# A change to a kernel

A Trainium2 kernel in Tile. Each change is traced through the code before it is run; then its result is given, and at the end why.

## The inputs

From the reference program:

~~~python
D_MODEL = 2048
BATCH = 1
SEQ = 256
DEPTH = 1
N_HEADS = 16
N_KV_HEADS = 4
HEAD_DIM = 128
ROPE_DIM = HEAD_DIM // 4
ROPE_THETA = 500000.0
IDX_HEADS = 16
IDX_DIM = 64
IDX_ROPE_DIM = IDX_DIM // 4
TOPK_MAX = 256
Q_BLOCK = 128
D_INNER = 2 * D_MODEL
SSM_HEAD_DIM = 64
SSM_HEADS = D_INNER // SSM_HEAD_DIM
SSM_GROUPS = 8
SSM_STATE = 128
CONV_WIDTH = 4
CHUNK = 128
CONV_CH = D_INNER + 2 * SSM_GROUPS * SSM_STATE
D_FF = 5504
LN_EPS = 1e-5
RMS_EPS = 1e-5
DEEPNORM_ALPHA = (2 * DEPTH) ** 0.25
DEEPNORM_BETA = (8 * DEPTH) ** -0.25
IN_WIDTHS = (N_HEADS * HEAD_DIM, N_KV_HEADS * HEAD_DIM, N_KV_HEADS * HEAD_DIM,
             IDX_HEADS * IDX_DIM, IDX_DIM, IDX_HEADS,
             D_INNER, CONV_CH, SSM_HEADS, 2 * D_MODEL)
W_IN_TOTAL = sum(IN_WIDTHS)
kernel_name = "hybrid_dsa_mamba2_macaron_deepnorm"
_first_inputs = setup_inputs
~~~

The reference program's inputs, by name, type and shape:

~~~text
x: float32 [1, 256, 2048]
ln1_g: float32 [1, 2048]
ln1_b: float32 [1, 2048]
ffn1_w_gu: float32 [1, 2048, 11008]
ffn1_w_down: float32 [1, 5504, 2048]
w_in: float32 [1, 2048, 18576]
conv_w: float32 [1, 4, 6144]
conv_b: float32 [1, 6144]
dt_bias: float32 [1, 64]
A_log: float32 [1, 64]
D_skip: float32 [1, 64]
ssm_norm_w: float32 [1, 4096]
w_o_attn: float32 [1, 2048, 2048]
w_o_ssm: float32 [1, 4096, 2048]
w_out: float32 [1, 2048, 2048]
ln2_g: float32 [1, 2048]
ln2_b: float32 [1, 2048]
ffn2_w_gu: float32 [1, 2048, 11008]
ffn2_w_down: float32 [1, 5504, 2048]
ln3_g: float32 [1, 2048]
ln3_b: float32 [1, 2048]
~~~

## The kernel

This version passes the check below. Parts that the changes do not touch are left out, as marked.

~~~python
import math
from contextlib import ExitStack
import numpy as np
import concourse.bass as bass
import concourse.tile as tile
from concourse import mybir
from concourse._compat import with_exitstack
F32 = mybir.dt.float32
FR = mybir.dt.float32r
I32 = mybir.dt.int32
AF = mybir.ActivationFunctionType
ALU = mybir.AluOpType
AX = mybir.AxisListType
P = 128
S = 256
NT = 2
D = 2048
DC = D // P
DFF = 5504
FC = DFF // P
DI = 4096
G = 8
NH = 64
N_HEADS = 16
N_KV = 4
IDX_HEADS = 16
N_TOP = 64
ALPHA = 2.0 ** 0.25
LN_EPS = 1e-5
RMS_EPS = 1e-5
NEG_CAUSAL = -2.0e38
NEG_TAKEN = -3.0e38
MASKED = -1.0e30
CHUNK = 2048
PIECE = 1024
TAIL = 3
HEAD = 4
LAST = 7
Q0, K0, V0, QI0, KI0, WI0 = 0, 2048, 2560, 3072, 4096, 4160
Z0 = 4176
XS0 = Z0 + DI
B0 = XS0 + DI
C0 = B0 + 1024
DT0 = C0 + 1024
GA0 = DT0 + NH
GS0 = GA0 + D
def _r(a, n):
    return np.arange(a, a + n)
def _gu_cols():
    out = []
    for b in range(0, DFF, 256):
        n = min(256, DFF - b)
        out.append(np.concatenate([_r(b, n), _r(DFF + b, n)]))
    return out
def _plain_cols(n, step=512):
    return [_r(b, step) for b in range(0, n, step)]
def _normed_cols():
    return _plain_cols(D)[:-1] + [_r(D - 512, 256), _r(D - 256, 256)]
def _in_cols():
    att = np.concatenate([_r(QI0, 512), _r(KI0, 64), _r(WI0, 16), _r(DT0, 64), _r(QI0 + 512, 512), _r(K0, 512),
                          _r(V0, 512), _r(Q0, 2048)])
    cuts = [0, 512, 912] + [912 + 512 * i for i in range(1, 7)] + [4240]
    blocks = {"att": [att[a:b] for a, b in zip(cuts[:-1], cuts[1:])]}
    blocks["ga"] = [_r(GA0 + c, 512) for c in range(0, D, 512)]
    blocks["gs"] = [_r(GS0 + c, 512) for c in range(0, D, 512)]
    ssd = []
    for g in range(G):
        ssd.append(np.concatenate([_r(B0 + 128 * g, 128), _r(C0 + 128 * g, 128)]))
        ssd.append(_r(XS0 + 512 * g, 512))
        ssd.append(_r(Z0 + 512 * g, 512))
    blocks["ssd"] = ssd
    return blocks
IN_ORDER = ("att", "ga", "ssd", "gs")
def _chunks(nk, n, lead=False):
    pk = PIECE // n
    ck = CHUNK // n // pk * pk
    out, k = [], 0
    while k < nk:
        c = min(ck // 2 if lead and k < ck else ck, nk - k)
        out.append((k, c))
        k += c
    return out
def _offsets(cols, nk):
    offs, at = [], 0
    for c in cols:
        offs.append((at, nk, len(c)))
        at += nk * len(c) * P
    return offs
class Gemm:
    def __init__(self, w, off, nk, n, act, done, name, start=None, lead=False):
        self.w, self.off, self.nk, self.n, self.act, self.done, self.name = w, off, nk, n, act, done, name
        self.start, self.lead = start, lead
@with_exitstack
def hybrid_layer(ctx: ExitStack, tc: tile.TileContext, A, out):
    nc = tc.nc
    consts = ctx.enter_context(tc.tile_pool(name="consts", bufs=1))
    slots = ctx.enter_context(tc.tile_pool(name="slots", bufs=8))
    rawp = ctx.enter_context(tc.tile_pool(name="rawp", bufs=3))
    splitp = ctx.enter_context(tc.tile_pool(name="splitp", bufs=4))
    tmp = ctx.enter_context(tc.tile_pool(name="tmp", bufs=1))
    psg = ctx.enter_context(tc.tile_pool(name="psg", bufs=4, space=bass.MemoryType.PSUM))
    psa = ctx.enter_context(tc.tile_pool(name="psa", bufs=4, space=bass.MemoryType.PSUM))
    dram = ctx.enter_context(tc.tile_pool(name="dram", bufs=1, space=bass.MemoryType.DRAM))
    ctx.enter_context(tc.manual_schedule())
    uid = [0]
    def nm(s):
        uid[0] += 1
        return f"{s}_{uid[0]}"
    def slot(shape, dt=F32, name="slot"):
        return slots.tile(shape, dt, name=nm(name), tag="slot")
    def unit(i, shape=(P, 512), dt=F32):
        return tmp.tile(list(shape), dt, name=nm(f"u{i}"), tag=f"u{i}")
    def aux(shape=(P, 512)):
        return psa.tile(list(shape), F32, name=nm("aux"), tag="aux")
    cst = consts.tile([P, 384], F32, name="cst")
    par = consts.tile([P, 336], F32, name="par")
    rows = consts.tile([P, 192], F32, name="rows")
# ... lines 118 to 127 left out
    def step():
        for ch in (fast, slow):
            while ch:
                try:
                    next(ch[0])
                    break
                except StopIteration:
                    ch.pop(0)
        for g in list(side):
            try:
                next(g)
            except StopIteration:
                side.remove(g)
    def drain(ch):
        while ch:
            for _ in ch[0]:
                pass
            ch.pop(0)
    def load(i, cut=0):
        pc = pieces[i]
        job, ck = pc["job"], pc["chunk"]
        if ck and "raw" not in pc:
            w = ck * job.n
            raw = pc["raw"] = rawp.tile([P, CHUNK], F32, name=nm("raw"), tag="raw")
            for a in range(0, w, cut or w):
                b = min(w, a + (cut or w))
                nc.sync.dma_start(raw[:, a:b], bass.AP(tensor=job.w.tensor,
                                                       offset=job.w.offset + job.off + pc["k0"] * job.n * P + a,
                                                       ap=[[w, P], [1, b - a]]))
    def high(i, cut=0):
# ... lines 158 to 164 left out
        hi = pc["at"][0] if "at" in pc else splitp.tile([P, PIECE], FR, name=nm("hi"), tag="hi")
        pc["hi"] = hi[:, :nk * n].rearrange("p (k n) -> p k n", n=n)
        for b in range(0, nk * n, cut or nk * n):
            c = slice(b, b + (cut or nk * n))
            nc.scalar.copy(hi[:, c], pc["src"][:, c])
    def low_(i, eng=None, cut=0):
        pc = pieces[i]
        n, nk = pc["job"].n, pc["nk"]
        lo = pc["at"][1] if "at" in pc else splitp.tile([P, PIECE], FR, name=nm("lo"), tag="lo")
        pc["lo"] = lo[:, :nk * n].rearrange("p (k n) -> p k n", n=n)
        src = pc["src"].rearrange("p (k n) -> p k n", n=n)
        for k in range(0, nk, cut or nk):
            ks = slice(k, k + (cut or nk))
            (eng or nc.vector).tensor_sub(pc["lo"][:, ks], src[:, ks], pc["hi"][:, ks].bitcast(F32))
    def split_to(ih, il):
        ih, il = min(len(pieces) - 1, ih), min(len(pieces) - 1, il)
        while state["hi"] <= ih or state["lo"] <= il:
            if state["hi"] <= ih:
                high(state["hi"])
                state["hi"] += 1
            if state["lo"] <= il and state["lo"] < state["hi"]:
                low_(state["lo"])
                state["lo"] += 1
    def add_job(job):
        pk = PIECE // job.n
        job.first = len(pieces)
        for c0, cn in _chunks(job.nk, job.n, job.lead):
            for k0 in range(c0, c0 + cn, pk):
                pieces.append(dict(job=job, k0=k0, nk=min(pk, c0 + cn - k0), chunk=cn if k0 == c0 else 0))
        job.count = len(pieces) - job.first
    def begin(j):
        j.ps = [psg.tile([P, 512], F32, name=nm("ps"), tag="ps") for _ in range(NT)]
        if j.start:
            fast.append(j.start())
# ... lines 199 to 211 left out
    def run_pieces(j, a, b):
        for i in range(j.first + a, j.first + b):
            split_to(i + 3, i + 2)
            step()
            mm(i, range(NT))
    def run(jobs_, skip=0):
        for j in jobs_:
            if not skip:
                begin(j)
            run_pieces(j, skip, j.count)
            skip = 0
            j.done(j.ps)
    eps = consts.tile([P, 1], F32, name="eps")
    nc.gpsimd.memset(eps, LN_EPS)
    def root_table():
        d = tmp.tile([P, 1], F32, name=nm("dummy"), tag="dummy")
        nc.scalar.activation(d, eps, AF.Sqrt)
    def ln_gather(stats, t):
        w = tmp.tile([P, 8], F32, name=nm("ve"), tag="ve", bufs=2)
        nc.vector.bn_aggr(w[:, 0:2], stats[:, t])
        nc.scalar.activation(w[:, 5:6], w[:, 1:2], AF.Sqrt, bias=eps)
        return w
    def ln_rest(w):
        mv, var, y, nmr, sd, a = w[:, 0:2], w[:, 2:3], w[:, 3:4], w[:, 4:5], w[:, 5:6], w[:, 6:7]
        nc.vector.tensor_scalar(var, mv[:, 1:2], LN_EPS, None, op0=ALU.add)
        nc.vector.reciprocal(y, sd)
        nc.vector.scalar_tensor_tensor(a, y, var, y, op0=ALU.mult, op1=ALU.mult)
        nc.vector.tensor_scalar(a, a, -0.5, 1.5, op0=ALU.mult, op1=ALU.add)
        nc.vector.tensor_mul(y, y, a)
        nc.vector.scalar_tensor_tensor(nmr, mv[:, 0:1], -1.0, y, op0=ALU.mult, op1=ALU.mult)
        return y, nmr
    def ln_stats(stats, t):
        return ln_rest(ln_gather(stats, t))
    def boundary(jl, jn, fin, which, scratch):
# ... lines 246 to 249 left out
        for i in range(HEAD):
            pieces[n + i]["at"] = [h[:, i] for h in heads]
        y, stats = fin["y"], fin["stats"]
        new, rs = {}, {}
        def norm(t, a, b, eng):
            yc = y[:, t, a * P:b * P]
            if eng is nc.scalar:
                nc.scalar.activation(yc, yc, AF.Identity, bias=rs[t][1], scale=rs[t][0])
            else:
                eng.tensor_scalar(yc, yc, rs[t][0], rs[t][1], op0=ALU.mult, op1=ALU.add)
        def turn(c, t):
            pt = [aux((P, 2, P)) for _ in range(2)]
            for k in range(4):
                nc.tensor.transpose(pt[k // 2][:, k % 2], y[:, t, (4 * c + k) * P:(4 * c + k + 1) * P], ident)
            f = unit(t + 2 * (c % 2), (P, 4, P))
            hi, lo = (v[:, 4 * c:4 * c + 4, t * P:(t + 1) * P] for v in (new["hi"], new["lo"]))
            def affine(k, eng):
                kc = 4 * c + k
                g, b = lnp[:, 2 * which, kc:kc + 1], lnp[:, 2 * which + 1, kc:kc + 1]
                if eng is nc.scalar:
                    nc.scalar.activation(f[:, k], pt[k // 2][:, k % 2], AF.Identity, bias=b, scale=g)
                else:
                    eng.tensor_scalar(f[:, k], pt[k // 2][:, k % 2], g, b, op0=ALU.mult, op1=ALU.add)
            def high_(k):
                nc.scalar.copy(hi[:, k], f[:, k])
            def rest_(k, eng):
                eng.tensor_sub(lo[:, k], f[:, k], hi[:, k].bitcast(F32))
            return affine, high_, rest_
        def turn_all(c, t, eng, low_eng):
            affine, high_, rest_ = turn(c, t)
            for k in range(4):
                affine(k, eng)
            high_(slice(0, 4))
            rest_(slice(0, 4), low_eng)
        for i in range(n - TAIL, n):
            mm(i, [0])
# ... lines 286 to 352 left out
        def rest():
            turn_all(3, 0, nc.vector, nc.gpsimd)
            turn_all(3, 1, nc.vector, nc.gpsimd)
            yield
        fast.append(rest())
        def store():
# ... lines 359 to 369 left out
            for t in range(NT):
                for cb in range(4):
                    cs = slice(cb * 512, (cb + 1) * 512)
                    nc.gpsimd.tensor_mul(y[:, t, cs], y[:, t, cs], gb[:, 0, cs])
                    yield
# ... lines 375 to 379 left out
    def with_norm(j, cb, res, fin):
        c0 = _normed_cols()[cb][0]
        cs = slice(c0, c0 + j.n)
        def load(c):
            w = len(_normed_cols()[c])
            at = _normed_cols()[c][0]
            fin["r", c] = [unit(4 + 2 * (c % 2) + t, (P, w)) for t in range(NT)]
            for t in range(NT):
                nc.scalar.dma_start(fin["r", c][t], res[t * P:(t + 1) * P, at:at + w])
        def start():
            if cb == 0:
                root_table()
                fin["y"] = slot([P, NT, D], F32, "y")
                fin["stats"] = tmp.tile([P, NT, 5, 6], F32, name=nm("stats"), tag="stats")
                load(0)
            if cb < len(_normed_cols()) - 1:
                load(cb + 1)
            yield
        def evac(t):
            yt = fin["y"][:, t, cs]
            nc.vector.scalar_tensor_tensor(yt, fin["r", cb][t], ALPHA, j.ps[t][:, :j.n], op0=ALU.mult, op1=ALU.add)
            nc.vector.bn_stats(fin["stats"][:, t, cb, :], yt)
        def done(ps):
            def work():
                for t in range(NT):
                    evac(t)
                    yield
            fast.append(work())
        j.start, j.evac, j.done = start, evac, done
        return j
    def ffn(wgu, wdn, get_act, res):
        ht = {}
        fin = {}
        def h_tiles(q):
            if q not in ht:
                nk = min(16, FC - 16 * q)
                ht[q] = (slot([P, nk, S], FR, "h_hi"), slot([P, nk, S], FR, "h_lo"))
            return ht[q]
        def gu_done(b, w):
            def f(ps):
                nf = w // P
                def work():
                    hs = [unit(t, (P, 256)) for t in range(NT)]
                    for t in range(NT):
                        nc.scalar.activation(hs[t][:, :w], ps[t][:, :w], AF.Silu)
                    yield
                    for t in range(NT):
                        nc.vector.scalar_tensor_tensor(hs[t][:, :w], hs[t][:, :w], 0.5, ps[t][:, w:2 * w],
                                                       op0=ALU.mult, op1=ALU.mult)
                    yield
                    pt = aux((P, 2, S))
                    for ff in range(nf):
                        for t in range(NT):
                            nc.tensor.transpose(pt[:, ff, t * P:(t + 1) * P], hs[t][:, ff * P:(ff + 1) * P], ident)
                    kc = 2 * b
                    hi, lo = h_tiles(kc // 16)
                    k_ = slice(kc % 16, kc % 16 + nf)
                    nc.scalar.copy(hi[:, k_], pt[:, :nf])
                    yield
                    nc.vector.tensor_sub(lo[:, k_], pt[:, :nf], hi[:, k_].bitcast(F32))
                fast.append(work())
            return f
        def h_act(kc):
            hi, lo = ht[kc // 16]
            return hi[:, kc % 16], lo[:, kc % 16]
# ... lines 445 to 451 left out
    def get_act(kc):
        return act["hi"][:, kc], act["lo"][:, kc]
    mx = {}
    sm = {n: consts.tile(sh, F32, name="sm_" + n) for n, sh in dict(
        wi=[P, NT, IDX_HEADS], dt=[P, NT, NH], a=[P, NT, NH], wx=[P, NH], ea=[P, NH], dh=[P, NH], na=[P, NT, NH]).items()}
    ATT_SEGS = [
# ... lines 458 to 467 left out
    def tables():
        at = slot([P, 320], F32, "tables")
        nc.scalar.dma_start(at, A["cst"][:, 384:704])
        mx["low"] = at[:, 0:128]
        mx["rope_q"] = at[:, 128:256].rearrange("p (t k r) -> p t k r", t=2, k=2)
        mx["rope_i"] = at[:, 256:320].rearrange("p (t k r) -> p t k r", t=2, k=2)
        yield
    def rope(ev, t, off, nh, hd):
        rot = hd // 4
        r = rot // 2
        tab = mx["rope_q" if hd == 128 else "rope_i"]
        u = unit(2, (P, 2, 256))
        xv = ev[:, off:off + nh * hd].rearrange("p (h d) -> p h d", d=hd)
        a = u[:, 0, :nh * rot].rearrange("p (h d) -> p h d", d=rot)
        b = u[:, 1, :nh * rot].rearrange("p (h d) -> p h d", d=rot)
# ... lines 483 to 487 left out
    WIDTH = {"ki": 64, "wi": 16, "dt": 64, "qi": 64, "q": 128, "k": 128, "v": 128}
    def att_done(b):
        segs = ATT_SEGS[b]
        def first():
            mx["qT"] = slot([P, N_HEADS, S], F32, "qT")
            kv = slot([P, 4096], F32, "kv")
            mx["kT"] = kv[:, 0:1024].rearrange("p (h s) -> p h s", s=S)
            mx["V"] = kv[:, 1024:2048].rearrange("p (t d) -> p t d", t=NT)
            mx["qiT"] = kv[:, 2048:4096].rearrange("p (h s) -> p h s", s=S)
            mx["kiT"] = tmp.tile([P, S], F32, name=nm("kiT"), tag="k1")
        def work(ps):
            evs = []
            spans = [(off, off + nh * WIDTH[k]) for k, _, nh, off in segs if k != "v"]
            c0, c1 = min(x[0] for x in spans), max(x[1] for x in spans)
            for t in range(NT):
                ev = unit(t)
                evs.append(ev)
                nc.scalar.copy(ev[:, c0:c1], ps[t][:, c0:c1])
                for k, h0, nh, off in segs:
                    if k == "v":
                        nc.scalar.copy(mx["V"][:, t, h0 * P:(h0 + nh) * P], ps[t][:, off:off + nh * P])
                    elif k == "wi":
                        nc.vector.tensor_copy(sm["wi"][:, t], ps[t][:, off:off + 16])
                    elif k == "dt":
                        nc.vector.tensor_add(sm["dt"][:, t], ps[t][:, off:off + 64], rows[:, 0:64])
                    elif k == "ki":
                        rope(ev, t, off, 1, 64)
                    else:
                        rope(ev, t, off, nh, 64 if k == "qi" else 128)
            if b == 1:
                slow.append(dt_work())
            yield
            yield
            for k, h0, nh, off in segs:
                if k == "ki":
                    u = unit(2, (P, NT, 128))
                    for t in range(NT):
                        nc.vector.tensor_copy(u[:, t].rearrange("p (r d) -> p r d", r=2),
                                              evs[t][:, None, off:off + 64].to_broadcast([P, 2, 64]))
                    yield
                    pt = aux((P, S))
                    for t in range(NT):
                        nc.tensor.transpose(pt[:, t * P:(t + 1) * P], u[:, t], ident)
                    nc.scalar.copy(mx["kiT"], pt)
                    yield
                elif k in ("q", "k", "qi"):
                    dst = mx[k + "T"]
                    h, ncol = (h0 // 2, nh // 2) if k == "qi" else (h0, nh)
                    for c in range(0, ncol, 2):
                        pt = aux((P, 2, S))
                        for i in range(2):
                            for t in range(NT):
                                nc.tensor.transpose(pt[:, i, t * P:(t + 1) * P],
                                                    evs[t][:, off + (c + i) * P:off + (c + i + 1) * P], ident)
                        nc.scalar.copy(dst[:, h + c:h + c + 2], pt)
                        yield
            if b == 2:
                slow.append(indexer())
            if b == 5:
                slow.append(attention())
        def f(ps):
            if b == 0:
                first()
            fast.append(work(ps))
        return f
    def dt_work():
        w = unit(6, (P, 4, 2 * NH))
        x_ = sm["dt"].rearrange("p t h -> p (t h)")
        e, s, s2, acc = (w[:, i] for i in range(4))
# ... lines 557 to 581 left out
        nc.tensor.matmul(pa[:, 2], tri[:, 127:128].to_broadcast([P, P]), dta[:, 0], start=True, stop=True)
        nc.scalar.copy(sm["a"], pa[:, 0:2])
        nc.scalar.mul(sm["na"], pa[:, 0:2], -1.0)
        nc.vector.tensor_sub(sm["wx"], pa[:, 2], sm["a"][:, 0])
# ... lines 586 to 592 left out
        for t in range(NT):
            nc.tensor.transpose(pt[:NH, t], sm["a"][:, t], ident)
        at = unit(6, (P, NT, P))
        nc.scalar.copy(at[:NH], pt[:NH])
        yield
        nc.scalar.dma_start(adr.rearrange("t h l -> h t l"), at[:NH])
    def indexer():
        sc = mx["sc"] = unit(4, (P, NT, S))
        am = mx["am"] = unit(5, (P, NT, S))
        low = mx["low"]
        for t in range(NT):
            nk = (t + 1) * P
            nh = 512 // nk
            for h0 in range(0, IDX_HEADS, 2 * nh):
                lgs = [aux((P, nh, nk)) for _ in range(2)]
                for j in range(nh):
                    for o in range(2):
                        hp = slice(64 * o, 64 * o + 64)
                        nc.tensor.matmul(lgs[o][:, j], mx["qiT"][hp, h0 // 2 + j, t * P:(t + 1) * P],
                                         mx["kiT"][hp, :nk], start=True, stop=True)
                rs = [unit((3, 6)[o], (P, nh, nk)) for o in range(2)]
                for o in range(2):
                    nc.scalar.activation(rs[o], lgs[o], AF.Relu, scale=64 ** -0.5 * IDX_HEADS ** -0.5)
                yield
                for o in range(2):
                    for j in range(nh):
                        h = h0 + 2 * j + o
                        w = sm["wi"][:, t, h:h + 1]
                        if h == 0:
                            nc.vector.tensor_scalar(sc[:, t, :nk], rs[o][:, j], w, None, op0=ALU.mult)
                        else:
                            nc.vector.scalar_tensor_tensor(sc[:, t, :nk], rs[o][:, j], w, sc[:, t, :nk],
                                                           op0=ALU.mult, op1=ALU.add)
                    if o == 0:
                        yield
            dg = slice(t * P, nk)
            row = sc[:, t, :nk]
            fill = unit(6, (P, P))
            nc.vector.tensor_scalar(fill, low, -1.0, -NEG_CAUSAL, op0=ALU.add, op1=ALU.mult)
            nc.vector.tensor_mul(sc[:, t, dg], sc[:, t, dg], low)
            nc.vector.tensor_add(sc[:, t, dg], sc[:, t, dg], fill)
            yield
            for i in range(N_TOP // 8):
                m8 = tmp.tile([P, 8], F32, name=nm("m8"), tag="m8", bufs=2)
# ... lines 637 to 644 left out
    def attention():
        mx["at_hi"] = slot([P, N_HEADS, S], FR, "at_hi")
        mx["at_lo"] = slot([P, N_HEADS, S], FR, "at_lo")
        todo = [(kv, t) for kv in range(N_KV) for t in range(NT)]
        live, n = [], 0
        while todo or live:
            if todo and n % 5 == 0:
                live.append(attend(*todo.pop(0)))
            n += 1
            for u in list(live):
                try:
                    next(u)
                except StopIteration:
                    live.remove(u)
            yield
    def attend(kv, t):
        scale = P ** -0.5
        nk = (t + 1) * P
        nh = 512 // nk
        ts_ = slice(t * P, nk)
        st = tmp.tile([P, 3, 4], F32, name=nm("st"), tag="st", bufs=2)
        pr, sps = [], []
# ... lines 667 to 672 left out
        for j0, sp in sps:
            p_ = unit(6 + j0 // 2, (P, nh, nk))
            nc.vector.tensor_add(p_, sp, mx["am"][:, t, None, :nk].to_broadcast([P, nh, nk]))
            nc.vector.tensor_reduce(st[:, 0, j0:j0 + nh], p_, axis=AX.X, op=ALU.max)
            pr += [p_[:, j] for j in range(nh)]
            if j0 + nh < 4:
                yield
        nc.vector.tensor_scalar(st[:, 0], st[:, 0], -scale, None, op0=ALU.mult)
        yield
        for j in range(4):
            nc.scalar.activation(pr[j], pr[j], AF.Exp, bias=st[:, 0, j:j + 1], scale=scale,
                                 accum_out=st[:, 1, j:j + 1])
        yield
        nc.vector.reciprocal(st[:, 2], st[:, 1])
        for j in range(4):
            nc.vector.tensor_scalar(pr[j], pr[j], st[:, 2, j:j + 1], None, op0=ALU.mult)
        yield
        pv, pend = None, []
        for c in range(t + 1):
            pt = aux((P, 4, P))
            for j in range(4):
                nc.tensor.transpose(pt[:, j], pr[j][:, c * P:(c + 1) * P], ident)
            pT = unit(4 - c, (P, 4, P))
            nc.scalar.copy(pT, pt)
            pend.append(pT)
            if c:
                pv = aux((P, 4, P))
                nc.tensor.matmul(pv, mx["V"][:, 0, kv * P:(kv + 1) * P], pend[0], start=True, stop=False)
            yield
        if pv is None:
            pv = aux((P, 4, P))
        nc.tensor.matmul(pv, mx["V"][:, t, kv * P:(kv + 1) * P], pend[t], start=t == 0, stop=True)
        yield
        hi, lo = mx["at_hi"][:, 4 * kv:4 * kv + 4, ts_], mx["at_lo"][:, 4 * kv:4 * kv + 4, ts_]
        nc.scalar.copy(hi, pv)
        yield
        nc.vector.tensor_sub(lo, pv, hi.bitcast(F32))
    def ga_done(cb):
        def work(ps):
            if cb == 0:
                mx["ga"] = slot([P, NT, D], F32, "ga")
            for t in range(NT):
                nc.scalar.activation(mx["ga"][:, t, cb * 512:(cb + 1) * 512], ps[t], AF.Tanh, scale=0.5)
                yield
        return lambda ps: fast.append(work(ps))
    def gs_done(cb):
        def work(ps):
            mx["gs", cb] = [unit((2, 0, 4, 6)[cb] + t) for t in range(NT)]
            for t in range(NT):
                nc.scalar.activation(mx["gs", cb][t], ps[t], AF.Tanh, scale=0.5)
                yield
        return lambda ps: fast.append(work(ps))
    def oa_done(cb):
        def work(ps):
            for t in range(NT):
                m = mx["ga"][:, t, cb * 512:(cb + 1) * 512]
                nc.vector.scalar_tensor_tensor(m, m, 1.0, ps[t], op0=ALU.add, op1=ALU.mult)
                yield
        return lambda ps: fast.append(work(ps))
    def os_done(cb):
        cs = slice(cb * 512, (cb + 1) * 512)
        def work(ps):
            if cb == 0:
                mx["m_hi"] = slot([P, DC, S], FR, "m_hi")
                mx["m_lo"] = slot([P, DC, S], FR, "m_lo")
            for t in range(NT):
                g = mx["gs", cb][t]
                nc.vector.scalar_tensor_tensor(g, g, 1.0, ps[t], op0=ALU.add, op1=ALU.mult)
            yield
            for t in range(NT):
                m = mx["ga"][:, t, cs]
                (nc.gpsimd if t == 0 else nc.vector).tensor_add(m, m, mx["gs", cb][t])
            yield
            low = None
            for c in range(4 * cb, 4 * cb + 4, 2):
                pt = aux((P, 2, S))
                for i in range(2):
                    for t in range(NT):
                        nc.tensor.transpose(pt[:, i, t * P:(t + 1) * P],
                                            mx["ga"][:, t, (c + i) * P:(c + i + 1) * P], ident)
                if low:
                    low()
                hi, lo = mx["m_hi"][:, c:c + 2], mx["m_lo"][:, c:c + 2]
                nc.scalar.mul(hi, pt, 0.5)
                low = lambda lo=lo, pt=pt, hi=hi: nc.vector.scalar_tensor_tensor(
                    lo, pt, 0.5, hi.bitcast(F32), op0=ALU.mult, op1=ALU.subtract)
                yield
            low()
        return lambda ps: fast.append(work(ps))
    zz = {}
    bct = {}
    def conv_steps(evs, c0, cts, dst, a):
        pt = aux((P, 2, S))
        for i in range(2):
            for t in range(NT):
                nc.tensor.transpose(pt[:, i, t * P:(t + 1) * P], evs[t][:, (c0 + i) * P:(c0 + i + 1) * P], ident)
        for i, ct in enumerate(cts):
            nc.scalar.activation(a[:, i], pt[:, i], AF.Identity, bias=conv_b[:, ct:ct + 1],
                                 scale=conv_w[:, ct, 3:4])
        yield
        for n, (j, i) in enumerate(((2, 0), (2, 1), (1, 0), (1, 1), (0, 0), (0, 1))):
            d, ct = 3 - j, cts[i]
            nc.vector.scalar_tensor_tensor(a[:, i, d:], pt[:, i, :S - d], conv_w[:, ct, j:j + 1], a[:, i, d:],
                                           op0=ALU.mult, op1=ALU.add)
            if n == 2:
                yield
        yield
        nc.scalar.activation(dst, a, AF.Tanh, scale=0.5)
        yield
        nc.vector.scalar_tensor_tensor(dst, dst, 1.0, a, op0=ALU.add, op1=ALU.mult)
        yield
    def bc_done(g):
        def work(ps):
            if "ssd" not in mx:
                mx["ssd"] = slot([P, 8, 512], F32, "ssd")
            ev = unit(3, (P, NT, 256))
            for t in range(NT):
                nc.scalar.copy(ev[:, t], ps[t][:, :256])
            bct[g] = mx["ssd"][:, 6 + g % 2].rearrange("p (c s) -> p c s", c=2)
            yield
            yield from conv_steps([ev[:, t] for t in range(NT)], 0, (32 + g, 40 + g), bct[g], unit(2, (P, 2, S)))
        return lambda ps: fast.append(work(ps))
    def x_done(g):
        return lambda ps: side.append(ssd(g, ps))
    def z_done(g):
        def work(ps):
            zz[g] = mx["ssd"][:, 4:6]
            for t in range(NT):
                nc.scalar.activation(zz[g][:, t], ps[t], AF.Tanh, scale=0.5)
            yield
            for t in range(NT):
                nc.vector.scalar_tensor_tensor(zz[g][:, t], zz[g][:, t], 1.0, ps[t], op0=ALU.add, op1=ALU.mult)
                yield
        return lambda ps: fast.append(work(ps))
    def ssd(g, ps):
        half = g // 4
        buf = mx["ssd"]
        xs = buf[:, 0:2].rearrange("p a (c s) -> p (a c) s", s=S)
        dec = buf[:, 2:4].rearrange("p a (h l) -> p (a h) l", l=P)
        hs = slice(8 * g, 8 * g + 8)
        h8 = lambda v: v.rearrange("p (h d) -> p h d", d=64)
        bc8 = lambda v: v[:, :, None].to_broadcast([P, 8, 64])
        tsl = [slice(t * P, (t + 1) * P) for t in range(NT)]
        bT, cT = bct[g][:, 0], bct[g][:, 1]
        v = {}
        def evac():
            if g % 4 == 0:
                mx["s_hi", half] = slot([P, 16, S], FR, "s_hi")
                mx["s_lo", half] = slot([P, 16, S], FR, "s_lo")
            v["ev"] = [unit(t) for t in range(NT)]
            for t in range(NT):
                nc.scalar.copy(v["ev"][t], ps[t])
        def conv(q):
            if q not in v:
                v[q] = conv_steps(v["ev"], 2 * q, (4 * g + 2 * q, 4 * g + 2 * q + 1), xs[:, 2 * q:2 * q + 2],
                                  unit(2 + q, (P, 2, S)))
            next(v[q])
        def decay_load(t):
            nc.scalar.dma_start(dec, bass.AP(tensor=adr.tensor, offset=adr.offset + (t * NH + 8 * g) * P,
                                             ap=[[0, P], [P, 8], [1, P]]))
        def decay_mask():
            nc.gpsimd.tensor_add(dec, dec, negT[:, None, :].to_broadcast([P, 8, P]))
        def decay_exp(t, q):
            for j in range(4 * q, 4 * q + 4):
                nc.scalar.activation(dec[:, j], dec[:, j], AF.Exp, bias=sm["na"][:, t, 8 * g + j:8 * g + j + 1])
        def heads(t):
            px = aux()
            for c in range(4):
                nc.tensor.transpose(px[:, c * P:(c + 1) * P], xs[:, c, tsl[t]], ident)
            v["xdt", t], v["xd", t] = unit(t), unit(4 + t)
            nc.vector.tensor_mul(h8(v["xdt", t]), h8(px), bc8(sm["dt"][:, t, hs]))
            nc.scalar.copy(v["xd", t], px)
        def skip(t):
            nc.gpsimd.tensor_mul(h8(v["xd", t]), h8(v["xd", t]), bc8(sm["dh"][:, hs]))
        def cross(t):
            pcb = aux((P, 2, P))
            nc.tensor.matmul(pcb[:, 0], bT[:, tsl[t]], cT[:, tsl[t]], start=True, stop=True)
            if t == 0:
                v["small"] = tmp.tile([P, 2, P], F32, name=nm("cb"), tag="k1")
                nc.tensor.transpose(pcb[:, 1], bT[:, 0:P], ident)
                nc.scalar.copy(v["small"][:, 1], pcb[:, 1])
            nc.scalar.mul(v["small"][:, t], pcb[:, 0], 0.25)
        def weigh():
            v["xw"] = unit(6)
            nc.gpsimd.tensor_mul(h8(v["xw"]), h8(v["xdt", 0]), bc8(sm["wx"][:, hs]))
        def mix(t):
            nc.gpsimd.tensor_mul(dec, dec, v["small"][:, t, None, :].to_broadcast([P, 8, P]))
        def to_state():
            pst = aux()
            nc.tensor.matmul(pst, v["small"][:, 1], v["xw"], start=True, stop=True)
            v["st"] = unit(7)
            nc.scalar.copy(v["st"], pst)
        def diag(t):
            v["py"] = aux()
            for h in range(8):
                nc.tensor.matmul(v["py"][:, h * 64:(h + 1) * 64], dec[:, h], v["xdt", t][:, h * 64:(h + 1) * 64],
                                 start=True, stop=True, skip_group_check=True)
        def add_diag(t):
            nc.vector.tensor_add(v["xd", t], v["py"], v["xd", t])
        def from_state():
            po = aux()
            nc.tensor.matmul(po, cT[:, tsl[1]], v["st"], start=True, stop=True)
            v["yo"] = unit(6)
            nc.vector.tensor_mul(h8(v["yo"]), h8(po), bc8(sm["ea"][:, hs]))
        def add_state():
            nc.gpsimd.tensor_add(v["xd", 1], v["xd", 1], v["yo"])
        def gate(t):
            nc.gpsimd.tensor_mul(v["xd", t], v["xd", t], zz[g][:, t])
        def square(t):
            v["rs"] = tmp.tile([P, 4], F32, name=nm("rs"), tag="rs", bufs=2)
            nc.scalar.activation(unit(6), v["xd", t], AF.Square, accum_out=v["rs"][:, 0:1])
        def rms():
            x_, y, a = (v["rs"][:, i:i + 1] for i in range(3))
            nc.vector.tensor_scalar(x_, x_, 1.0 / (4 * 512), RMS_EPS, op0=ALU.mult, op1=ALU.add)
            nc.vector.tensor_scalar(y.bitcast(I32), x_.bitcast(I32), 1, None, op0=ALU.logical_shift_right)
            nc.vector.tensor_scalar(y.bitcast(I32), y.bitcast(I32), -1.0, float(0x5F3759DF), op0=ALU.mult,
                                    op1=ALU.add)
            for it in range(3):
                nc.gpsimd.tensor_mul(a, y, y)
                nc.gpsimd.tensor_mul(a, a, x_)
                nc.gpsimd.tensor_scalar(a, a, -0.5, 1.5, op0=ALU.mult, op1=ALU.add)
                nc.gpsimd.tensor_mul(y, y, a)
            nc.gpsimd.tensor_scalar(y, y, 0.5, None, op0=ALU.mult)
            v["r"] = y
        def normed(t):
            nc.scalar.mul(v["xd", t], v["xd", t], v["r"])
        def put_hi(t):
            v["yt"] = aux((P, 4, P))
            for c in range(4):
                nc.tensor.transpose(v["yt"][:, c], v["xd", t][:, c * P:(c + 1) * P], ident)
            for c in range(4):
                nc.scalar.activation(mx["s_hi", half][:, 4 * (g % 4) + c, tsl[t]], v["yt"][:, c], AF.Identity,
                                     scale=norm_w[:, 4 * g + c:4 * g + c + 1])
        def put_lo(t):
            for c in range(4):
                k = 4 * (g % 4) + c
                nc.vector.scalar_tensor_tensor(mx["s_lo", half][:, k, tsl[t]], v["yt"][:, c],
                                               norm_w[:, 4 * g + c:4 * g + c + 1],
                                               mx["s_hi", half][:, k, tsl[t]].bitcast(F32),
                                               op0=ALU.mult, op1=ALU.subtract)
        plan = (
            (0, evac), (1, decay_load, 0), (1, conv, 0), (2, conv, 0), (2, conv, 1), (3, conv, 0), (3, conv, 1),
            (3, decay_mask), (4, conv, 0), (4, conv, 1), (5, conv, 0), (5, decay_exp, 0, 0), (5, conv, 1),
            (6, conv, 1), (7, decay_exp, 0, 1), (8, heads, 0), (8, cross, 0), (9, mix, 0), (9, heads, 1),
            (9, weigh), (10, skip, 0), (11, to_state), (11, diag, 0), (12, add_diag, 0), (12, cross, 1),
            (12, decay_load, 1), (13, gate, 0), (14, square, 0), (14, decay_mask), (15, rms), (15, decay_exp, 1, 0),
            (16, decay_exp, 1, 1), (17, mix, 1), (17, from_state), (18, normed, 0), (18, skip, 1), (19, put_hi, 0),
            (20, put_lo, 0), (20, diag, 1), (21, add_diag, 1), (22, add_state), (22, gate, 1), (23, square, 1),
            (24, rms), (26, normed, 1), (27, put_hi, 1), (28, put_lo, 1))
        for n in range(29):
            for at, f, *args in plan:
                if at == n:
                    f(*args)
            yield
    def plain(w, key_act, nk, done, cols=_plain_cols(D)):
        return [Gemm(w, off, k, n, key_act, done(i), "w") for i, (off, k, n) in enumerate(_offsets(cols, nk))]
    def from_mx(name):
        def f(kc):
            if name == "s":
                return mx["s_hi", kc // 16][:, kc % 16], mx["s_lo", kc // 16][:, kc % 16]
            return mx[name + "_hi"][:, kc], mx[name + "_lo"][:, kc]
        return f
    ic = _in_cols()
    gin = {k: [(A["in_" + k], o) for o in _offsets(ic[k], DC)] for k in IN_ORDER}
    def in_jobs(key, done, sel=slice(None)):
        return [Gemm(w, o[0], o[1], o[2], get_act, done(i), key) for i, (w, o) in list(enumerate(gin[key]))[sel]]
    def ssd_done(i):
        return (bc_done, x_done, z_done)[i % 3](i // 3)
    x = A["x"]
    scr1 = dram.tile([S, D], F32, name="scr1")
    scr2 = dram.tile([S, D], F32, name="scr2")
    adr = dram.tile([NT, NH, P], F32, name="adr")
    f1, fin1 = ffn(A["gu1"], A["dn1"], get_act, x)
    j_att = in_jobs("att", att_done)
    j_ga = in_jobs("ga", ga_done)
    j_gs = in_jobs("gs", gs_done)
    j_s0 = in_jobs("ssd", ssd_done, slice(0, 12))
    j_s1 = in_jobs("ssd", ssd_done, slice(12, 24))
    j_oa = plain(A["oa"], from_mx("at"), DC, oa_done)
    j_os = plain(A["os"], from_mx("s"), DI // P, os_done)
    fin2 = {}
    j_ow = plain(A["ow"], from_mx("m"), DC, lambda cb: None, _normed_cols())
    for cb, j in enumerate(j_ow):
        with_norm(j, cb, scr1, fin2)
    f2, fin3 = ffn(A["gu2"], A["dn2"], get_act, scr2)
    f1[0].lead = True
    for js in (f1, j_att, j_ga, j_s0, j_oa, j_s1, j_gs, j_os, j_ow, f2):
        for j in js:
            add_job(j)
    xr = slot([P, DC, S], F32, "xr")
    act["hi"] = slot([P, DC, S], FR, "x_hi")
    act["lo"] = slot([P, DC, S], FR, "x_lo")
    def x_load(a, b):
        nc.sync.dma_start(xr[:, a:b], A["xT"][:, a:b])
    def x_split(a, b):
        nc.scalar.copy(act["hi"][:, a:b], xr[:, a:b])
        nc.vector.tensor_sub(act["lo"][:, a:b], xr[:, a:b], act["hi"][:, a:b].bitcast(F32))
    x_load(0, 1)
    load(0, 512)
    x_load(1, 2)
    x_split(0, 1)
    high(0, 512)
    low_(0, cut=1)
    x_split(1, 2)
    state["hi"] = state["lo"] = 1
    for q in range(1, 3):
        x_load(2 * q, 2 * q + 2)
        x_split(2 * q, 2 * q + 2)
        split_to(q, q)
    for q in range(3, 5):
        x_load(2 * q, 2 * q + 2)
    def x_rest():
        for q in range(3, 8):
            x_split(2 * q, 2 * q + 2)
            if q + 2 < 8:
                x_load(2 * q + 4, 2 * q + 6)
            yield
    side.append(x_rest())
    nc.scalar.dma_start(cst, A["cst"][:, 0:384])
    nc.scalar.dma_start(par, A["par"])
    r = A["rows"]
    nc.scalar.dma_start(rows, bass.AP(tensor=r.tensor, offset=r.offset, ap=[[0, P], [1, 192]]))
    def run_to_norm(js, beside=None):
        run(js[:-1])
        begin(js[-1])
        if beside:
            fast.append(beside)
        run_pieces(js[-1], 0, js[-1].count - TAIL)
# ... lines 1001 to 1003 left out
    run(j_ga)
    run(j_s0)
    run(j_oa)
    run(j_s1)
    run(j_gs)
    drain(slow)
# ... lines 1010 to 1016 left out
    def last_rows():
        for cb in range(4):
            for k in range(2):
                nc.scalar.dma_start(gb[:, k, cb * 512:(cb + 1) * 512],
                                    bass.AP(tensor=r.tensor, offset=r.offset + (4 + k) * D + cb * 512,
                                            ap=[[0, P], [1, 512]]))
            yield
# ... lines 1024 to 1029 left out
    def scaled(t, cols):
        nc.gpsimd.tensor_mul(y[:, t, cols], y[:, t, cols], gain[:, cols])
    def scale_rows():
        for _ in range(3):
            yield
        for c0, c1 in ((0, 512), (512, 1024), (1024, 1536), (1536, 1792)):
            for t in range(NT):
                scaled(t, slice(c0, c1))
            yield
    side.append(scale_rows())
# ... lines 1040 to 1042 left out
    for i in range(4, LAST):
        pieces[n - LAST + i]["at"] = [h[:, i - 4] for h in heads]
    split_to(n - 1, n - 1)
    drain(fast)
    drain(side)
    def finish(t):
        jl.evac(t)
        scaled(t, slice(D - 256, D))
        w = tmp.tile([P, 8], F32, name=nm("ve"), tag="ve", bufs=2)
        mv, var, inv, neg, sd, a = w[:, 0:2], w[:, 2:3], w[:, 3:4], w[:, 4:5], w[:, 5:6], w[:, 6:7]
# ... lines 1053 to 1060 left out
        nc.gpsimd.tensor_mul(inv, inv, a)
        blocks = [slice(c, c + 512) for c in (1536, 0, 512, 1024)]
        for cols in blocks:
            yt = y[:, t, cols]
            nc.vector.scalar_tensor_tensor(yt, gain[:, cols], neg, yt, op0=ALU.mult, op1=ALU.add)
        for k, cols in enumerate(blocks):
            yt = y[:, t, cols]
            if k == 0:
                nc.scalar.mul(yt, yt, inv)
                nc.gpsimd.tensor_add(yt, yt, shift[:, cols])
            else:
                nc.vector.scalar_tensor_tensor(yt, yt, inv, shift[:, cols], op0=ALU.mult, op1=ALU.add)
            nc.sync.dma_start(out[t * P:(t + 1) * P, cols], yt)
# ... lines 1074 to 1077 left out
def pack(w, cols, lead=False):
    nk = w.shape[0] // P
    out = []
    for b, c in enumerate(cols):
        wb = w[:, c].reshape(nk, P, len(c)).transpose(1, 0, 2)
        out += [wb[:, k:k + n].reshape(-1) for k, n in _chunks(nk, len(c), lead and b == 0)]
    return np.concatenate(out)
def _consts():
    c = np.zeros((P, 704), np.float32)
    i = np.arange(P)
    c[:, 0:128] = np.eye(P)
    c[:, 128:256] = i[:, None] <= i[None, :]
    c[:, 256:384] = np.where(i[:, None] <= i[None, :], 0.0, MASKED)
    c[:, 384:512] = i[None, :] <= i[:, None]
    for at, rot in ((512, 32), (640, 16)):
        inv = (1.0 / (500000.0 ** (np.arange(0, rot, 2, dtype=np.float32) / np.float32(rot)))).astype(np.float32)
        ang = np.arange(S, dtype=np.float32)[:, None] * inv[None, :]
        cs, sn = np.cos(ang).astype(np.float32), np.sin(ang).astype(np.float32)
        tab = np.stack([np.concatenate([cs, cs], 1), np.concatenate([-sn, sn], 1)], 1)
        c[:, at:at + 4 * rot] = tab.reshape(2, P, 2 * rot).transpose(1, 0, 2).reshape(P, 4 * rot)
    return c
def _cols128(v):
    return v.reshape(-1, P).T
def layout(i):
    f = lambda n: np.asarray(i[n])
    x = f("x")[0]
    d = {"x": x, "xT": x.T.reshape(DC, P, S).transpose(1, 0, 2)}
# ... lines 1105 to 1114 left out
    d["cst"] = _consts()
    d["par"] = np.concatenate(
        [_cols128(f(n)[0]) for n in ("ln1_g", "ln1_b", "ln2_g", "ln2_b", "ssm_norm_w")]
        + [f("conv_w")[0].T.reshape(48, P, 4).transpose(1, 0, 2).reshape(P, 192), _cols128(f("conv_b")[0])], axis=1)
    d["rows"] = np.concatenate([f("dt_bias")[0], f("A_log")[0], f("D_skip")[0]])
    d["lnrows"] = np.stack([f(n)[0] for n in ("ln1_g", "ln1_b", "ln2_g", "ln2_b", "ln3_g", "ln3_b")])
    return {k: np.ascontiguousarray(v) for k, v in d.items()}
def kernel(**inputs):
    import concourse.bacc as _bacc
    from concourse.bass_utils import run_bass_kernel_spmd as _run
    nc = _bacc.Bacc("TRN2", target_bir_lowering=False, num_devices=1)
    arrays, args = {}, {}
    for name, a in layout(inputs).items():
        arrays[f"in_{name}_dram"] = a
        args[name] = nc.dram_tensor(f"in_{name}_dram", a.shape, mybir.dt.from_np(a.dtype), kind="ExternalInput").ap()
    out = nc.dram_tensor("out_0_dram", (S, D), F32, kind="ExternalOutput").ap()
# ... lines 1131 to 1135 left out
~~~

## The check

Each version is built for the chip and then run in the instruction-level simulator with its race detector on. The run must end, and the outputs must be finite and agree with the reference within bounds. A version can fail by a data race, a semaphore race, a deadlock, NaN or inf, wrong values, a read of memory that it has not written, or a refusal by the build. The simulator fills memory that was never written with NaN and refuses most reads of bytes that still belong to an earlier tile. Tile gives a tile its slot at its first write; tiles of one tag take their slots in the order in which the code first writes them, while other ready work may be reordered; a deadlock over slots is found when the kernel is built.

## Change 1, to the kernel above

~~~diff
--- before.py
+++ after.py
@@ -64,10 +64,11 @@
     blocks["ga"] = [_r(GA0 + c, 512) for c in range(0, D, 512)]
     blocks["gs"] = [_r(GS0 + c, 512) for c in range(0, D, 512)]
     ssd = []
-    for g in range(G):
-        ssd.append(np.concatenate([_r(B0 + 128 * g, 128), _r(C0 + 128 * g, 128)]))
-        ssd.append(_r(XS0 + 512 * g, 512))
-        ssd.append(_r(Z0 + 512 * g, 512))
+    for g in range(0, G, 2):
+        ssd.append(np.concatenate([_r(c + 128 * h, 128) for h in (g, g + 1) for c in (B0, C0)]))
+        for h in (g, g + 1):
+            ssd.append(_r(XS0 + 512 * h, 512))
+            ssd.append(_r(Z0 + 512 * h, 512))
     blocks["ssd"] = ssd
     return blocks
 IN_ORDER = ("att", "ga", "ssd", "gs")
@@ -781,16 +782,29 @@
         yield
         nc.vector.scalar_tensor_tensor(dst, dst, 1.0, a, op0=ALU.add, op1=ALU.mult)
         yield
-    def bc_done(g):
+    def bc_done(pair):
         def work(ps):
             if "ssd" not in mx:
                 mx["ssd"] = slot([P, 8, 512], F32, "ssd")
-            ev = unit(3, (P, NT, 256))
-            for t in range(NT):
-                nc.scalar.copy(ev[:, t], ps[t][:, :256])
-            bct[g] = mx["ssd"][:, 6 + g % 2].rearrange("p (c s) -> p c s", c=2)
-            yield
-            yield from conv_steps([ev[:, t] for t in range(NT)], 0, (32 + g, 40 + g), bct[g], unit(2, (P, 2, S)))
+            ev = [unit(2 + t) for t in range(NT)]
+            for t in range(NT):
+                nc.scalar.copy(ev[t], ps[t])
+            yield
+            live = []
+            for n in range(10):
+                if n % 3 == 0 and n < 6:
+                    i = n // 3
+                    g = 2 * pair + i
+                    bct[g] = mx["ssd"][:, 6 + i].rearrange("p (c s) -> p c s", c=2)
+                    live.append(conv_steps(ev, 2 * i, (32 + g, 40 + g), bct[g], unit((0, 7)[i], (P, 2, S))))
+                for c in list(live):
+                    try:
+                        next(c)
+                    except StopIteration:
+                        live.remove(c)
+                if not live:
+                    break
+                yield
         return lambda ps: fast.append(work(ps))
     def x_done(g):
         return lambda ps: side.append(ssd(g, ps))
@@ -937,7 +951,8 @@
     def in_jobs(key, done, sel=slice(None)):
         return [Gemm(w, o[0], o[1], o[2], get_act, done(i), key) for i, (w, o) in list(enumerate(gin[key]))[sel]]
     def ssd_done(i):
-        return (bc_done, x_done, z_done)[i % 3](i // 3)
+        pair, k = i // 5, i % 5
+        return bc_done(pair) if k == 0 else (x_done, z_done)[(k - 1) % 2](2 * pair + (k - 1) // 2)
     x = A["x"]
     scr1 = dram.tile([S, D], F32, name="scr1")
     scr2 = dram.tile([S, D], F32, name="scr2")
@@ -946,8 +961,8 @@
     j_att = in_jobs("att", att_done)
     j_ga = in_jobs("ga", ga_done)
     j_gs = in_jobs("gs", gs_done)
-    j_s0 = in_jobs("ssd", ssd_done, slice(0, 12))
-    j_s1 = in_jobs("ssd", ssd_done, slice(12, 24))
+    j_s0 = in_jobs("ssd", ssd_done, slice(0, 10))
+    j_s1 = in_jobs("ssd", ssd_done, slice(10, 20))
     j_oa = plain(A["oa"], from_mx("at"), DC, oa_done)
     j_os = plain(A["os"], from_mx("s"), DI // P, os_done)
     fin2 = {}
~~~

### Trace

1. The diff, hunk by hunk.
 - `_in_cols`: the ssd blocks per pair become BC (512 wide), X(g), Z(g), X(g+1), Z(g+1), where they were BC (256), X, Z per group.
 - `bc_done(pair)`: `ev` becomes two full tiles on tags u2 and u3. Conv scratch moves to u0 and u7. Outputs go to `mx["ssd"][:, 6]` and `[:, 7]`. The two `conv_steps` are interleaved over `n`.
 - `ssd_done`: the index decodes by 5.
 - `j_s0`, `j_s1`: slices 0..10 and 10..20.

2. Columns and decoding. For pair 0 the concatenation is B0, C0, B1, C1, each 128 columns. `conv_steps(ev, 2 * i, (32 + g, 40 + g), ...)` takes blocks 0,1 for g=0 and 2,3 for g=1, which match. Index 0 gives bc_done(0); index 1 x_done(0); 2 z_done(0); 3 x_done(1); 4 z_done(1); 5 bc_done(1); 19 z_done(7). Ten jobs cover groups 0..3, so `half` 0 is complete before `j_s1`. How `layout` packs these columns is left out, so it decides nothing here.

3. Step counts. For n=512, `pk = PIECE // n` = 2 and `ck` = 2048//512//2*2 = 4. With nk=16 there are 4 chunks of 2 pieces, 8 pieces. For n=256, pk=4 and ck=8, giving 4 pieces. `run_pieces` calls `step()` once per piece. The old group took 4+8+8 = 20 steps. The new pair takes 40: BC 1..8, X(g) 9..16, Z(g) 17..24, X(g+1) 25..32, Z(g+1) 33..40. So `side.append(ssd(g, ps))` now comes at 16 and 32, then 56 and 72: gaps of 16 and 24 instead of a constant 20.

4. Does the new BC work overwrite bct of the earlier pair while it is in use? ssd(g) runs n=0 at step 17 and n=28 at step 45. ssd(g+1) runs n=0 at 33 and n=17 (`from_state`, last read of cT) at 50. The next BC work starts at step 49. Its conv for i=0 starts at 50 and writes region 6 by Tanh at 53, after ssd(g) ended. Its conv for i=1 starts at 53 and writes region 7 at 56, after 50. Both regions are free in time.

5. Scratch of the BC work. u7 holds `v["st"]`, last read at step 50 by `from_state`; the new u7 tile is first written at 53. u0 holds xdt of t=0, last read by `diag(0)` at n=11, step 44; new u0 is written at 50. u2 and u3 in ssd(g+1) are conv scratch, finished by n=6. ssd(g+2) starts with `evac` at step 57, while conv i=0 ended its reads of u0 at 54. Its conv for q=0 first writes u2 at 58, after `ev` was last read at 53. The loop bound 10 lets both generators end: i=1 starts at n=3 and makes its last write at n=7. Operands are SBUF or PSUM on ScalarE, VectorE and TensorE; nothing there touches PSUM from GpSimd.

6. Does Z(g+1) overwrite `zz` while ssd(g) needs it? `zz` is region 4:6 for every group. Z(g+1) is done after step 40, and its work starts at 41. ssd(g) last reads it in `gate(1)` at n=22, step 39. This closes, by two steps. The other direction: Z(g) work starts at 25, long before `gate(0)` of ssd(g) at n=13, step 30. Z(g+1) work at 41 precedes `gate(0)` of g+1 at step 46. Z of the next pair's first group comes after step 64, while ssd(g+1) read `zz` at step 55. All closed.

7. The 16-step gap inside the pair: which ssd buffers live past n=16? In ssd(g):
 - `heads(1)` at n=9 writes `v["xdt", 1]` on tag u1, read by `diag(1)` at n=20.
 - `dec` (region 2:4) is loaded for t=1 at n=12, mixed at n=17, read by `diag(1)` at n=20.
 - `v["xd", 1]` on tag u5 is read until `put_hi(1)` at n=27.

 Under the old gap of 20, `step()` walks `side` in order, so ssd(g) issued n=20 (`diag(1)`) just before ssd(g+1) issued n=0 (`evac`). That was an exact fit.

8. Run the new order, g=0 and g=1. Step 33: ssd(0) does n=16, then ssd(1) does n=0: `v["ev"] = [unit(t) for t in range(NT)]` and `nc.scalar.copy(v["ev"][t], ps[t])`. The t=1 copy is the first write of a new u1 tile. `tmp` has `bufs=1`, so that write must wait until the old u1 tile (xdt of t=1) is released. The release needs `diag(1)` of ssd(0), which is issued at step 37.

9. Could `diag(1)` simply go first? Step 34: ssd(1) n=1 runs `conv` for q=0, whose `pt = aux((P, 2, S))` is first written by transposes of `evs[t]` for t=0 and 1. Those for t=1 need the new u1 tile. Step 37: ssd(0) `diag(1)` takes `v["py"] = aux()`, another tile of tag aux. Tiles of one tag are first written in code order, so py comes after that pt. Chain: copy to the new u1 waits on `diag(1)`; `diag(1)` waits on PE behind the transposes of step 34, because `tc.manual_schedule()` keeps each engine to its written order; those transposes for t=1 wait on the new u1. The cycle does not depend on timing or on engine speed. Reordering other ready work does not break it, since the one order is fixed by the slot and the other by `tc.manual_schedule()`. PE order is fixed here by `tc.manual_schedule()`: each engine issues its instructions in the order in which the kernel writes them.

10. Second damage at the same place. ssd(1) `decay_load` at n=1 (step 34) rewrites `dec` right after ssd(0) `mix(1)` (n=17), and `decay_mask` follows at step 36. `diag(1)` at 37 would then use group 1's unexponentiated t=0 data, giving wrong values for group 0. Likewise u5: ssd(1) `heads(1)` at n=9 (step 42) takes a new u5 while `normed(1)` and `put_hi(1)` of ssd(0) (steps 43, 44) still use the old one. Here too the slot is asked for before the last reader is issued.

11. Could an omitted line change the gap? The body of `mm` and the lines around it are left out; the printed loop steps once per piece, and the plan fits 20 exactly. No printed line delays x_done for the second group.

12. Weighing. The wrong use of `dec` can only show if the kernel runs. The u1 slot cycle of steps 8 and 9 holds on every schedule that keeps each engine's written order, as `tc.manual_schedule()` makes it here, and is met when slots are assigned, at the build. The forecast is a deadlock over slots; wrong values would be next if the slots were somehow resolved.

Verdict before the run: it deadlocks (chance of passing: 4 in 100).

### Result

The version deadlocked.

~~~text
DeadlockException: Deadlock detected!
Tile u1_1399_8671 (needed by I-8673, InstTensorCopy from kernel.py::838) is waiting for a slot of tag 'u1' of pool 'tmp' (bufs=1); all of that tag's slots are held by u1_1370_8495.
Tile raw_1423_8858 (needed by I-8859, InstDMACopy from kernel.py::155) is waiting for a slot of tag 'raw' of pool 'rawp' (bufs=3); all of that tag's slots are held by raw_1400_8686, raw_1411_8747, raw_1418_8814.
If the tiles on a line above must be live at the same time, raise bufs= for their tag or give some of them another tag.
  line 1146, in kernel: with tile.TileContext(nc) as tc:
~~~

## Trying a fix

Steps 8 and 9 found it: `u1_1399_8671` is a new ev tile, `u1_1370_8495` the xdt tile awaiting `diag(1)`. The `raw` line shows stalled weight loads. Holding odd groups back four steps restores both gaps of 20; `u7` must then be requested after the shifted `from_state`.

~~~diff
--- before.py
+++ after.py
@@ -793,6 +793,6 @@
             live = []
             for n in range(10):
-                if n % 3 == 0 and n < 6:
-                    i = n // 3
+                if n in (0, 5):
+                    i = n // 5
                     g = 2 * pair + i
                     bct[g] = mx["ssd"][:, 6 + i].rearrange("p (c s) -> p c s", c=2)
@@ -808,5 +808,9 @@
         return lambda ps: fast.append(work(ps))
     def x_done(g):
-        return lambda ps: side.append(ssd(g, ps))
+        def work(ps):
+            for _ in range(4 * (g % 2)):
+                yield
+            yield from ssd(g, ps)
+        return lambda ps: side.append(work(ps))
     def z_done(g):
         def work(ps):
~~~

Groups start at steps 17, 37, 57 and 77, so `diag(1)` again precedes the next `evac`, and `dec` and `u5` fit too. Odd `from_state` moves to step 54; the second conversion starts at 55, finishing at 59 within ten rounds. The gates keep their order around `zz`, and `gs_done` asks for `u1` one step after the last `diag(1)`. At most three `aux` tiles overlap. Left-out lines remain the main risk. Chance of passing: 85 in 100.

The patched version passed the check.

The run confirms that gaps of 20 inside each half remove the slot cycle; the patched version was not run on a chip. The patch cures the fault and keeps the paired BC jobs. It starts each odd group four steps later, and the two BC conversions of a pair no longer overlap in the steps at which they issue work: by the code the first makes its last write at step 54 and the second starts at 55. No run tested that stagger alone, so "must be requested after" is unproven. Waiting inside `ssd` before its `plan` would serve as well.

## Why change 1 failed

The rule is the stated one of slots: a tag under `bufs=1` has one slot, handed on only after the old tile's last reader; and here `tc.manual_schedule()` keeps each engine to its written order, so `diag(1)` waits on PE behind transposes that read the new u1 tile. Before the change, the gap of 20 inside each half put `diag(1)` in the same step as the next `evac` and ahead of it, because `step()` walks `side` in order.

On a chip. The build stops while the instructions are being ordered, so no program exists and nothing reaches a chip.

The trace in hindsight. The forecast was right. Step 8 decided it: the u1 copy at step 33 against `diag(1)` at 37; step 9 closed the cycle.

Step 3 is false in "instead of a constant 20": `run(j_oa)` puts 32 further pieces between groups 3 and 4, so that gap was 52. The 20 holds inside each half, which is all the argument needs.

The result settles the u1 wait. It prints no aux line, and the link that closes step 9 rests on the PE order that `tc.manual_schedule()` fixes. The `dec` overwrite and the early u5 request of step 10 follow from the code but were not seen in a run. The patched version has neither: `dec` is reloaded at step 38 after `diag(1)` at 37, and the new u5 comes at 46 after `put_hi(1)` at 44. Step 2 also draws a false conclusion: that the packing in `layout` is left out does not show that it decides nothing, since a wrong packing would give wrong values. The patched version passed the check, so the packing fits the new blocks. Step 11 rests partly on left-out lines.

To carry over. When jobs are regrouped under generators that advance once per piece, recount the gap between successive generators, and check for each reused slot and shared buffer that the last reader of the old contents is issued before the next first write. In a shared buffer a reader issued later gets the new contents. For a slot, a reader issued later closes a deadlock where it waits, through data, slots or an engine order fixed by `tc.manual_schedule()`, on work that needs the new tile.
